# A change to a kernel

A Trainium2 kernel in raw Bass. Each change is traced through the code before it is run; then its result is given, and at the end why.

## The inputs

From the reference program:

~~~python
D_MODEL = 1024
BATCH = 1
SEQ = 512
DEPTH = 1
CHUNK = 64
MIX_WIDTH = D_MODEL
CONV_W = MIX_WIDTH // 2
LRU_W = MIX_WIDTH - CONV_W
N_CONV_HEADS = 8
N_LRU_HEADS = 8
CONV_HD = CONV_W // N_CONV_HEADS
LRU_HD = LRU_W // N_LRU_HEADS
SHORT_CONV_K = 3
LRU_CONV_K = 4
LRU_C = 8.0
N_IN = 3 * CONV_W + 2 * LRU_W
PEER_HEADS = 8
PEER_TOPK = 16
N_KEYS = 128
N_EXPERTS = N_KEYS * N_KEYS
PEER_DK = 128
PEER_DK_HALF = PEER_DK // 2
PEER_BLOCK = 128
EPS = 1e-6
MIX_WIDTH_2 = D_MODEL
MOBA_WIDTH = MIX_WIDTH_2 // 2
MOBA_HEAD_DIM = 64
MOBA_HEADS = MOBA_WIDTH // MOBA_HEAD_DIM
MOBA_BLOCK = 256
MOBA_TOPK = 3
QUERY_CHUNK = 128
GDN_WIDTH = MIX_WIDTH_2 - MOBA_WIDTH
GDN_HEAD_DIM = 128
GDN_HEADS = GDN_WIDTH // GDN_HEAD_DIM
GDN_CONV = 4
GDN_CHUNK = 64
IN_SPLITS = (MOBA_WIDTH,) * 4 + (GDN_WIDTH,) * 4 + (GDN_HEADS, GDN_HEADS)
IN_WIDTH = sum(IN_SPLITS)
RMS_EPS = 1e-6
NEG_INF = -1e30
_drawn_inputs = setup_inputs
def setup_inputs(seed=0):
    out = dict(first_inputs(seed))
    for name, value in second_inputs(seed + 1).items():
        if name != "x":
            out[name + "_2"] = value
    return out
def setup_inputs(seed=0):
    import zlib
    import numpy as np
    out = dict(_drawn_inputs(seed))
    spreads = {}
    factors = {'norm1_g': 3.989, 'b_r': 8.0, 'b_i': 8.0, 'gn_a': 7.615, 'gn_b': 7.588, 'norm2_g': 5.241}
    for name, (base, spread) in spreads.items():
        noise = np.random.default_rng([zlib.crc32(name.encode()), seed]).standard_normal(out[name].shape)
        drawn = base * np.exp(spread * noise) if base else spread * noise
        out[name] = __import__('jax').numpy.asarray(drawn.astype(out[name].dtype))
    for name, factor in factors.items():
        out[name] = (out[name] * factor).astype(out[name].dtype)
    return out
~~~

## The kernel

This version passes the check below. Parts that the changes do not touch are left out, as marked.

~~~python
from contextlib import ExitStack
import concourse.bass as bass
from concourse import mybir
P = 128
D = 1024
KC = D // P
T = 512
TB = T // P
F32 = mybir.dt.float32
F32R = mybir.dt.float32r
U32 = mybir.dt.uint32
ALU = mybir.AluOpType
# ... lines 13 to 15 left out
HEADS = 8
TOPK = 16
N_KEYS = 128
LOWEST = -3.0e38
RAW = 4
SPLIT = 2
U_IN = 0
U_OUT = U_IN + 20
U_Q = U_OUT + 8
U_EU = U_Q + 8
U_EV = U_EU + N_KEYS
U_IN2 = U_EV + N_KEYS
U_OUT2 = U_IN2 + 32
U_END = U_OUT2 + 8
QUAD = 4
WT = 32
# ... lines 32 to 37 stand in the diff
                  ("cbb", 4), ("br", 4), ("bi", 4), ("lam", 4), ("gdn", 1),
                  ("caw", 12), ("cbw", 16), ("c2w", 48), ("bada", 48), ("c", 8), ("alog", 4), ("dtb", 4)):
# ... lines 40 to 87 left out
        for what, tb in (("M", 0), ("M", 1), ("X", 0), ("M", 2), ("X", 1), ("M", 3), ("X", 2), ("X", 3)):
# ... lines 89 to 112 left out
    while len([st for st in steps if st[0] == "pv"]) < MH * TB:
# ... lines 114 to 165 left out
        self.eng, self.sem, self.n, self.at = eng, sem, 0, None
    def post(self, ins):
        ins.then_inc(self.sem, 1)
        self.n += 1
        return self.n
    def wait(self):
        self.eng.wait_ge(self.sem, self.n if self.at is None else self.at + self.n)
    def link(self, ins):
        self.post(ins)
        self.wait()
def build(nc, A, out):
    with ExitStack() as ctx:
        def sb(name, shape, dt=F32):
            return ctx.enter_context(nc.sbuf_tensor(name, shape, dt))
        def sem(name):
            return ctx.enter_context(nc.semaphore(name))
        PS = ctx.enter_context(nc.psum_tensor("PS", [P, 8, 512], F32))
        xres = sb("xres", [P, KC, T])
        act_hi = sb("act_hi", [P, KC, T], F32R)
        act_lo = sb("act_lo", [P, KC, T], F32R)
        raw = sb("raw", [P, RAW, D])
        w_hi = sb("w_hi", [P, SPLIT, D], F32R)
        w_lo = sb("w_lo", [P, SPLIT, D], F32R)
        ident = sb("ident", [P, P])
        ones = sb("ones", [P, P])
        upper = sb("upper", [P, P])
        iota = sb("iota", [P, P])
# ... lines 193 to 198 left out
        def region(name, start, *shape, dt=None):
            n = 1
            for s in shape:
                n *= s
            assert start + n <= ARENA, (name, start + n)
            used[name] = (start, start + n)
            ap = arena[:, start:start + n]
            if dt is not None:
                ap = ap.bitcast(dt)
            if len(shape) == 2:
                ap = ap.rearrange("p (a b) -> p a b", a=shape[0])
            if len(shape) == 3:
                ap = ap.rearrange("p (a b c) -> p a b c", a=shape[0], b=shape[1])
            return ap
# ... lines 213 to 244 left out
        halves = region("halves", 29848, 1, P)[:, 0, :]
# ... lines 246 to 256 stand in the diff
        topv = region("topv", 18688, 16, TOPK)
        topi = region("topi", 18944, 16, TOPK, dt=U32)
        topf = region("topf", 19200, 16, TOPK)
        bestv = region("bestv", 23312, TB * HEADS, TOPK)
        bestp = region("bestp", 19584, HEADS, TOPK, dt=U32)
        pick = region("pick", 19712, 2, 128, dt=U32)
# ... lines 263 to 272 stand in the diff
        IT = region("IT", 8192, TB, 512)
        Dm = region("Dm", 10240, TB, 512)
        DTm = region("DTm", 12288, TB, 512)
# ... lines 276 to 291 left out
        L = region("L", 22528, 3, 512)
# ... lines 293 to 318 left out
        def h4(ap):
# ... lines 320 to 327 stand in the diff
        ada_used = sem("ada_used")
# ... lines 329 to 331 left out
        raw_in = [sem(f"raw_in{i}") for i in range(RAW)]
        pool_made = sem("pool_made")
        pool_chain = sem("pool_chain")
        hi_split = sem("hi_split")
        lo_split = sem("lo_split")
        unit_done = sem("unit_done")
# ... lines 338 to 348 left out
        dve_chain = sem("dve_chain")
# ... lines 350 to 366 left out
        score_sb = sem("score_sb")
        ex_in = sem("ex_in")
        ex_out = sem("ex_out")
        routed_ready = sem("routed_ready")
        route_ps = sem("route_ps")
        route_sb = sem("route_sb")
        gelu_done = sem("gelu_done")
        gel_st = [sem("gel_st0"), sem("gel_st1")]
        hot_ready = sem("hot_ready")
        gate_ps = sem("gate_ps")
        gate_sb = sem("gate_sb")
        gate_st = [sem("gate_st0"), sem("gate_st1")]
# ... lines 379 to 384 stand in the diff
        bank_full = [sem(f"bank_full{b}") for b in range(2, 6)]
# ... lines 386 to 456 left out
        def full(ins, *name):
            ins.then_inc(bank_full[JOBS[name] % 4], 1)
        def freed(ins, *name):
            ins.then_inc(bank_free[JOBS[name] % 4], 1)
        block = ctx.enter_context(nc.Block())
        NQ = N_KEYS // QUAD
# ... lines 463 to 466 left out
        Y_SCALE = (13, 16, 17, 18, 19, 20, 20, 20)
# ... lines 468 to 475 stand in the diff
            if u < 8:
                return "gr", u - 4
            return ("xa", "gc", "gb")[(u - 8) % 3], (u - 8) // 3
        @block.sync
# ... lines 480 to 486 stand in the diff
                    if i >= 4:
                        sp_.wait_ge(ada_used, i - 3)
                    sp_.dma_start(ada_w[:, i % 4, :], A["w_ada"][h][:, 2048 * (i % 2):2048 * (i % 2) + 2048]
                                  ).then_inc(ada_in[i % 4], 16)
            sp_.dma_start(cols[:, :], A["cols"]).then_inc(consts_in, 16)
            ada_half(0)
            sp_.dma_start(xres[:, :, :], A["x"].rearrange("(c p) t -> p c t", p=P)).then_inc(x_in, 16)
            ada_half(1)
            sp_.dma_start(ba_w, A["w_ba"]).then_inc(ba_in, 16)
# ... lines 496 to 521 left out
            def quad(i, b):
                sp_.dma_start(gate_q[:, b, :], gates_d[i].rearrange("a p c n -> (a p) (c n)") if not isinstance(i, int)
                              else gates_d[i].rearrange("p c n -> p (c n)")).then_inc(gq_in[b], 16)
                sp_.dma_start(gel_q[:, b, :], gel_d[i].rearrange("a p c n -> (a p) (c n)") if not isinstance(i, int)
                              else gel_d[i].rearrange("p c n -> p (c n)")).then_inc(eq_in[b], 16)
            def expert_u(first, r):
                for k in range(RAW):
                    sp_.wait_ge(lo_split, r * RAW + (U_EU + first + k - RAW + 1))
                    sp_.dma_start(raw[:, k, :], A["expert_u"][bass.ds(r * RAW + (first + k), 1)].rearrange(
                        "a p n -> (a p) n")).then_inc(raw_in[k], 16)
            ahead = N2 + 8
# ... lines 533 to 539 stand in the diff
            with sp_.Fori(0, (N_KEYS - ahead) // RAW) as r:
                expert_u(ahead, r)
            for k in range(RAW):
                unit(U_EV + k, A["expert_v"][k])
            for b in range(2):
                sp_.wait_ge(gel_st[b], 16 * (N_KEYS // 4))
# ... lines 546 to 552 stand in the diff
                    quad(bass.ds(r * 2 + (b + 2), 1), b)
            for k in range(QUAD):
                unit(U_EV + N_KEYS - QUAD + k, A["expert_v"][N_KEYS - QUAD + k])
            for w in range(32):
                unit(U_IN2 + w, A["w_in2"][w])
            for w in range(8):
                if w == 2:
                    sp_.wait_ge(pv_done, MH * TB)
                    sp_.wait_ge(wu_ready, TB)
# ... lines 562 to 567 left out
        def _(pool):
# ... lines 569 to 593 left out
            def lower(u, k, r=None):
                at = (lambda v: v) if r is None else (lambda v: r + v)
                pool.wait_ge(hi_split, at(u + 1))
                pool.tensor_tensor(w_lo[:, k % SPLIT, :], raw[:, k % RAW, :], w_hi[:, k % SPLIT, :].bitcast(F32),
                                   ALU.subtract).then_inc(lo_split, 1)
# ... lines 599 to 616 left out
            for n in range(LEVELS):
# ... lines 618 to 621 left out
                                              pattern=[[-2 * b, P // (2 * b)], [0, b]], channel_multiplier=1))
# ... lines 623 to 631 stand in the diff
                pool.wait_ge(sq_ready, 24 + i + 1)
                if i > 1:
                    pool.wait_ge(sq_added, i - 1)
                pool.tensor_tensor(xsq, sq[:, 0, :] if i == 1 else xsq, sq[:, i % 2, :], ALU.add).then_inc(sq_added, 1)
            for st in STEPS2:
# ... lines 637 to 645 left out
                if kind == "mask":
                    if n == 0 and tb == 0:
                        pool.wait_ge(at_ready, TB)
# ... lines 649 to 651 left out
                    pool.tensor_tensor(h4(AO[:, tb % 2, :]), h4(AT[:, tb, :]),
# ... lines 653 to 665 stand in the diff
                mm.then_inc(unit_done, 1)
            def squares(first, count, index, mat):
                for c in range(count):
                    square_sum(first, c, count, index, mat)
            def square_sum(first, c, count, index, mat):
                if index >= 2 and c == 0:
                    pe.wait_ge(rms_ready, index - 1)
                pe.wait_ge(sq_ready, first + c + 1)
                mm = pe.matmul(PS[:, 6 + index % 2, :], mat[:, :], sq[:, (first + c) % 2, :],
# ... lines 675 to 679 left out
            def ada_half(h):
                pe.wait_ge(ada_acc, h + 1)
                for n in range(4):
                    mm = pe.matmul(PS[:, 5, 4 * h + n:4 * h + n + 1], acc[:, h % 2, n * P:(n + 1) * P], ones[:, 0:1],
# ... lines 684 to 736 left out
            for c in range(8):
# ... lines 738 to 741 left out
                linear(U_Q + c, U_Q + c, (U_Q + c) % 3, split=16 if c == 0 else None)
                if U_Q + c in ADA_AFTER:
                    ada_half(ADA_AFTER[U_Q + c])
# ... lines 745 to 764 stand in the diff
                    pe.wait_ge(gate_sb, at(g - 3))
                pe.wait_ge(hot_ready, at(g + 1))
                for t in range(GROUP):
                    s = (GROUP * k + t) % ONEHOT
                    mm = pe.matmul(PS[:, 2 + k % 4, t * P:(t + 1) * P], hot_i[:, s, :], hot_j[:, s, :],
                                   start=True, stop=True)
                mm.then_inc(gate_ps, 1)
# ... lines 772 to 786 stand in the diff
                        for n in range(3):
                            mm = pe.transpose(PS[:, 2, n * P:(n + 1) * P], routed_sb[tb][:, n, :], ident[:, :])
                        mm.then_inc(route_ps, 1)
# ... lines 790 to 794 left out
            with pe.Fori(0, (N2 - N1) // 8 - 1) as r:
                for k in range(8):
                    both(8 + k, r * 8, r * 16)
# ... lines 798 to 822 stand in the diff
                wait_free(pe, *name)
                for h in range(GH):
                    mm = pe.matmul(PS[:, b, h * P:(h + 1) * P], lhs(h), rhs(h), start=True, stop=True)
                full(mm, *name)
            def both_sums(i, c):
# ... lines 828 to 830 left out
                mm = pe.matmul(PS[:, 7, :], fin2[:, c, :], sq[:, i % 2, :], start=(i == 0), stop=(i == KC - 1))
                mm.then_inc(sq_used, 1)
# ... lines 833 to 838 left out
            def turned(name, src, n=4):
                b = bank(*name)
                wait_free(pe, *name)
                for h in range(n):
                    mm = pe.transpose(PS[:, b, h * P:(h + 1) * P], src(h), ident[:, :])
# ... lines 844 to 973 left out
        def _(act):
            chain = Chain(act, act_chain)
            def upper_part(u, k, r=None):
                at = (lambda v: v) if r is None else (lambda v: r + v)
                if r is None:
                    act.wait_ge(raw_in[k % RAW], 16 * (u // RAW + 1))
                else:
                    act.wait_ge(raw_in[k % RAW], r * (16 // RAW) + 16 * (u // RAW + 1))
                if r is not None or u >= SPLIT:
                    act.wait_ge(unit_done, at(u - SPLIT + 1))
                act.activation(w_hi[:, k % SPLIT, :], raw[:, k % RAW, :], ACT.Copy).then_inc(hi_split, 1)
# ... lines 985 to 1071 left out
            for c in range(8):
                act.wait_ge(unit_done, U_Q + c + 1)
                upper_part(U_Q + c + SPLIT, U_Q + c + SPLIT)
                act.activation(qT[:, c, :], PS[:, (U_Q + c) % 3, :], ACT.Copy).then_inc(q_sb, 1)
            for n in range(TB * 4):
# ... lines 1077 to 1082 stand in the diff
                upper_part(U_EU + u + SPLIT, k + SPLIT, r)
                b = (k // 2) % 2
                if not first and k % 2 == 0:
                    if r is None:
# ... lines 1087 to 1100 stand in the diff
                    store_gel(u, u, 0)
            with act.Fori(0, N1 // QUAD - 1) as r:
                for k in range(4):
                    expert_act(4 + k, k, r * 4)
                    if k % 2:
# ... lines 1106 to 1112 stand in the diff
            def gate_copy(g, k, b, r=None):
                at = (lambda v: v) if r is None else (lambda v: r + v)
                act.wait_ge(gate_ps, at(g + 1))
                t0 = (GROUP * k) % WT
                act.activation(stage_w[:, b, :].rearrange("p (j t) -> p j t", t=WT)[:, :, t0:t0 + GROUP],
                               PS[:, 2 + k % 4, :].rearrange("p (t j) -> p j t", t=GROUP), ACT.Copy).then_inc(gate_sb, 1)
            def eight(r=None):
                for k in range(8):
# ... lines 1121 to 1128 left out
                    if r is not None and k % 4 == 0:
                        act.wait_ge(gate_st[b], r * 16 + 16)
                    for g in (2 * k, 2 * k + 1):
                        gate_copy(g + (0 if r is None else 16), g, b, rg)
                    if k % 4 == 3:
                        n = 8 * (b + 1) + (0 if r is None else 16)
                        act.wait_ge(gate_sb, n if r is None else r * 16 + n)
                        if r is None:
                            dst = gates_d[:, :, b, :].rearrange("q p n -> p q n")
                        else:
# ... lines 1139 to 1145 stand in the diff
            with act.Fori(0, (N_KEYS - N2) // QUAD) as r:
                for k in range(QUAD):
# ... lines 1148 to 1156 stand in the diff
            for i, c in enumerate(X_ORDER):
                act.wait_ge(x_ready, 8 + i + 1)
                act.activation(act_hi[:, c, :], xres[:, c, :], ACT.Copy, scale=fgain[:, c:c + 1]).then_inc(ahi_ready, 1)
# ... lines 1160 to 1167 left out
            for st in STEPS2:
# ... lines 1169 to 1217 left out
                if kind == "tokens":
                    wait_full(act, "kt", tb)
                    act.wait_ge(tok_dve, tb + 1)
                    for h in range(GH):
                        ins = act.activation(cv[:, 4 + h, t], PS[:, bank("kt", tb), h * P:(h + 1) * P], ACT.Copy,
                                             scale=egcum[:, 32 + 4 * tb + h:33 + 4 * tb + h])
# ... lines 1224 to 1227 left out
                if kind == "solve":
# ... lines 1229 to 1231 left out
                    act.activation(AT[:, tb, :], PS[:, bank("u", tb), :], ACT.Copy).then_inc(wu_ready, 1)
                    act.wait_ge(wu_ready, tb + 1)
                    freed(act.nop(), "u", tb)
                if kind == "scan":
                    wait_full(act, "o", tb)
                    act.activation(otok[:, :, t], h4(PS[:, bank("o", tb), :]), ACT.Copy).then_inc(o_ready, 1)
                    act.wait_ge(o_ready, tb + 1)
                    freed(act.nop(), "o", tb)
# ... lines 1240 to 1246 stand in the diff
                if kind == "gsquare":
                    if n == 0:
                        act.wait_ge(bank_full[JOBS[("o", 0)] % 4], JOBS[("o", 0)] // 4 + 1)
                    for h in range(GH):
                        if n:
                            act.wait_ge(gsq_ready, 4 * (n - 1) + h + 1)
                        act.activation(gscratch[:, h, :], otok[:, h, t], ACT.Square,
                                       accum_out=gsum[:, 4 * n + h:4 * n + h + 1]).then_inc(gsq_ready, 1)
                if kind == "groot":
                    own = slice(0, 12) if n == 0 else slice(12, 16)
                    act.wait_ge(gsq_ready, own.stop)
                    act.activation(grms[:, own], gsum[:, own], ACT.Sqrt, bias=eps, scale=1.0 / P).then_inc(g_root, 1)
                if kind == "logits":
                    act.wait_ge(nm_ready, n + 1)
                    w = (n % 4 + 1) * P
                    act.activation(L[:, n % 3, 0:w], L[:, n % 3, 0:w], ACT.Exp, bias=nmax[:, n:n + 1],
                                   accum_out=psum_[:, n:n + 1]).then_inc(e_ready, 1)
# ... lines 1264 to 1278 left out
        def _(dve):
# ... lines 1280 to 1438 left out
            def add_square(c):
                dve.wait_ge(sq_ready, 16 + c + 1)
                if c:
                    dve.wait_ge(sq_used, 16 + c)
                    ins = v.tensor_tensor(rms[:, 0, :], rms[:, 0, :], sq[:, c % 2, :], ALU.add)
                else:
                    dve.wait_ge(rinv_ready, 9)
                    ins = v.tensor_copy(rms[:, 0, :], sq[:, 0, :])
                ins.then_inc(sq_used, 1)
            for c in range(8):
# ... lines 1449 to 1455 left out
                dve.wait_ge(unit_done, U_OUT + c + 1)
                v.scalar_tensor_tensor(out=xres[:, c, :], in0=PS[:, (U_OUT + c) % 3, :], scalar=ada[:, 16 + c:17 + c],
                                       in1=xres[:, c, :], op0=ALU.mult, op1=ALU.add).then_inc(x_ready, 1)
# ... lines 1459 to 1463 left out
            for h in (10, 11):
# ... lines 1465 to 1480 stand in the diff
                        chain.link(v.max(topv[:, n, 0:8], s))
# ... lines 1482 to 1511 left out
                v.tensor_tensor(bv, bv, zt.unsqueeze(2).to_broadcast([P, HEADS, TOPK]), ALU.subtract).then_inc(ex_in, 1)
                chain.link(v.tensor_copy(pickf[:, :, :], pick[:, :, :]))
                tf = topf[:, :, :].rearrange("p (h c) k -> p h c k", c=2)
                for c in range(2):
                    e3 = eq.rearrange("p (n a) -> p n a", a=16)
                    chain.link(v.tensor_tensor(e3, pickf[:, c, :].unsqueeze(2).to_broadcast([P, 128, 16]),
                                               iota16.unsqueeze(1).to_broadcast([P, 128, 16]), ALU.is_equal))
                    for h in range(HEADS):
                        eh = eq[:, 256 * h:256 * h + 256].rearrange("p (n a) -> p n a", a=16)
# ... lines 1521 to 1576 stand in the diff
                chain.post(v.tensor_scalar(fin2[:, c, :], ones[:, :], fsq[:, c:c + 1], None, ALU.mult))
            chain.wait()
            dve.nop().then_inc(fg_ready, 1)
            dve.wait_ge(fg_ready, 1)
            dve.wait_ge(unit_done, U_IN2)
# ... lines 1582 to 1587 stand in the diff
                    c = X_ORDER[i - 1]
                    dve.wait_ge(x_ready, 8 + i)
                    dve.wait_ge(ahi_ready, 24 + i)
                    v.scalar_tensor_tensor(out=act_lo[:, c, :], in0=xres[:, c, :], scalar=fgain[:, c:c + 1],
                                           in1=act_hi[:, c, :].bitcast(F32), op0=ALU.mult,
                                           op1=ALU.subtract).then_inc(alo_ready, 1)
# ... lines 1594 to 1614 left out
            for st in STEPS2:
# ... lines 1616 to 1737 left out
                if kind == "X":
# ... lines 1739 to 1745 left out
                    if n < LEVELS - 1:
                        freed(dve.nop(), "x", n, tb)
                    freed(dve.nop(), "xt", n, tb)
# ... lines 1749 to 1755 stand in the diff
                    per_head(VB[:, tb % 2, :], ("vt", tb), beta, 4 * tb)
                    chain.wait()
                    freed(dve.nop(), "kt", tb)
                    freed(dve.nop(), "vt", tb)
                    dve.nop().then_inc(tok_dve, 1)
                if kind == "read" and tb:
                    wait_full(dve, "ws", tb)
                    v.tensor_tensor(M1[:, tb % 2, :], AT[:, tb, :], PS[:, bank("ws", tb), :], ALU.subtract).then_inc(vn_ready, 1)
# ... lines 1764 to 1842 left out
def units(w, order=None):
# ... lines 1844 to 1847 left out
def kernel(**inputs):
# ... lines 1849 to 1854 left out
    e = {
# ... lines 1856 to 1861 left out
        "w_i": a["w_i"][0],
# ... lines 1863 to 1868 stand in the diff
    e["w_out2"] = units(a["w_out_2"][0])
    e["w_ba"] = w2[:, 4096:].reshape(KC, P, 8).transpose(1, 0, 2).reshape(P, 64)
    vectors = dict(n1=a["norm1_g"], n2=a["norm2_g"], fin=a["final_g"], pre2=a["norm_pre_w_2"], post2=a["norm_post_w_2"],
                   gn=_np.concatenate([a["gn_a"], a["gn_b"]], axis=-1), cbb=a["conv_b_b"], br=a["b_r"], bi=a["b_i"],
# ... lines 1873 to 1884 left out
~~~

## The check

Each version is built for the chip and then run in the instruction-level simulator with its race detector on. The run must end, and the outputs must be finite and agree with the reference within bounds. A version can fail by a data race, a semaphore race, a deadlock, NaN or inf, wrong values, a read of memory that it has not written, or a refusal by the build. The simulator fills memory that was never written with NaN and refuses most reads of bytes that still belong to an earlier tile. The race detector takes semaphore waits and drains, with what follows from them, as order. Queue order serves between TensorE's matmuls and transposes, except in the row-tile case below; on another engine it does not order a compute instruction's write after an earlier compute instruction's read, whatever the distance. It also counts as data races, when nothing orders them, two engines on one PSUM bank and 32-partition quadrant, reads included; two matmuls from different row tiles of one tiling mode into one bank and quadrant; and two Pool instructions in which different Q7 cores both read or both write the same 16 partitions, the cores being counted from each operand's start partition. A wait on an engine's compute instruction covers its earlier compute instructions. Most reads of SBUF or PSUM bytes last written under another tensor's name are refused, padding included.

## Change 1, to the kernel above

~~~diff
--- before.py
+++ after.py
@@ -32,6 +32,11 @@
 GROUP = 4
 ONEHOT = 16
 TOK_PER_UNIT = 8
+TD = 384
+GT = TD // P
+TB_ORDER = (3, 0, 1, 2)
+RING = 6
+SLOTS = 128
 COLS = {}
 _n = 0
 for _name, _k in (("n1", 8), ("n2", 8), ("fin", 8), ("pre2", 8), ("post2", 8), ("gn", 8),
@@ -246,11 +251,16 @@
         ba_w = region("ba_w", 29976, 1, 64)[:, 0, :]
         S = region("S", 0, TB * HEADS * 2, N_KEYS)
         stage_w = region("stage_w", 0, 2, N_KEYS * WT)
+        htok = region("htok", 24600, 1, D)[:, 0, :]
+        hsum = region("hsum", 25624, KC, P)
+        vacc = region("vacc", 25624, 1, D)[:, 0, :]
+        rows = [region(f"rows{i}", at, 1, D)[:, 0, :] for i, at in
+                enumerate((26648, 29592, 16384, 17408, 14336, 15360))]
         qT = region("qT", 8192, HEADS, T)
         hot_i = region("hot_i", 8192, ONEHOT, P)
         hot_j = region("hot_j", 8192 + ONEHOT * P, ONEHOT, P)
         keys = region("keys", 12288, HEADS, 256)
-        gel = region("gel", 12288, 2, 1024)
+        gel = region("gel", 12288, 2, 2 * TD)
         cand = region("cand", 14336, HEADS, 256)
         eq = region("eq", 16384, 2048, 1)[:, :, 0]
         rep = region("rep", 18432, 1, 256)[:, 0, :]
@@ -263,10 +273,14 @@
         pickf = region("pickf", 19968, 2, 128)
         zs = region("zs", 23824, 2, TB * HEADS)
         routed_sb = [region(f"routed{i}", 20240 + 384 * i, 3, 128) for i in range(TB)]
-        routeT = region("routeT", 21776, 3, T)
-        gate_q = region("gate_q", 0, 2, 2048)
-        gel_q = region("gel_q", 4096, 2, 2048)
-        craw = region("craw", 14336, 2, 512)
+        routeT = region("routeT", 21776, 3, TD)
+        row_f = region("row_f", 22928, 1, 128)[:, 0, :]
+        row_i = region("row_i", 23056, 1, 128, dt=U32)[:, 0, :]
+        dots = region("dots", 23888, 1, SLOTS)[:, 0, :]
+        dgel = region("dgel", 24016, 1, SLOTS)[:, 0, :]
+        gate_q = region("gate_q", 0, 2, QUAD * TD)
+        gel_q = region("gel_q", 3072, 2, QUAD * TD)
+        craw = region("craw", 8192, 2, TD)
         cv = region("cv", 0, 12, T)
         th2 = region("th2", 6144, 2, T)
         AT = region("AT", 6144, TB, 512)
@@ -320,8 +334,8 @@
             return ap.rearrange("p (h n) -> p h n", h=GH)
         def dram(name, shape):
             return nc.dram_tensor(name, shape, F32).ap()
-        gates_d = dram("gates_d", [N_KEYS // QUAD, P, T // WT, QUAD * WT])
-        gel_d = dram("gel_d", [N_KEYS // QUAD, P, QUAD, T])
+        gates_d = dram("gates_d", [N_KEYS // QUAD, P, TD // WT, QUAD * WT])
+        gel_d = dram("gel_d", [N_KEYS // QUAD, P, QUAD, TD])
         consts_in = sem("consts_in")
         x_in = sem("x_in")
         ada_in = [sem(f"ada_in{i}") for i in range(4)]
@@ -379,6 +393,18 @@
         gq_in = [sem("gq_in0"), sem("gq_in1")]
         eq_in = [sem("eq_in0"), sem("eq_in1")]
         craw_ready = sem("craw_ready")
+        hsum_ready = sem("hsum_ready")
+        htok_ps = sem("htok_ps")
+        htok_ready = sem("htok_ready")
+        rows_known = sem("rows_known")
+        rows_got = [sem(f"rows_got{i}") for i in range(RING)]
+        rows_used = sem("rows_used")
+        dots_gelu = sem("dots_gelu")
+        dots_ready = sem("dots_ready")
+        coef_ready = sem("coef_ready")
+        vacc_ready = sem("vacc_ready")
+        tail_done = sem("tail_done")
+        dve_lo = sem("dve_lo")
         chi_ready = sem("chi_ready")
         clo_ready = sem("clo_ready")
         done_out = sem("done_out")
@@ -468,8 +494,30 @@
         GATE_BANKS = ((3, 4), (6, 7))
         X_ORDER = (6, 7, 0, 1, 2, 3, 4, 5)
         GATES = 5
-        N1 = 48
-        N2 = N1 + T // TOK_PER_UNIT
+        N1 = 64
+        N2 = N1 + TD // TOK_PER_UNIT
+        DOTS_IN_U = [(3 * d) // 2 for d in range(64)]
+        DOTS_AFTER = 20
+        DOTS_IN_V = [v // 2 for v in range(SLOTS - 64 - DOTS_AFTER)]
+        SUMS_FROM, SUMS_TO = 30, 126
+        SUMS_IN_V = [SUMS_FROM + (SUMS_TO - SUMS_FROM) * d // SLOTS for d in range(SLOTS)]
+        def slot_unit(s):
+            if s < 64:
+                return N1 + DOTS_IN_U[s] // 2 - 1
+            if s < 64 + DOTS_AFTER:
+                return N2 + 2 * (s - 64) // 3
+            if s < SLOTS:
+                return N_KEYS + DOTS_IN_V[s - 64 - DOTS_AFTER] - 3
+            return N_KEYS + SUMS_IN_V[s - SLOTS] - 3
+        def lowered(u):
+            if u < U_EV:
+                return lo_split, u + 1
+            if u < U_IN2:
+                n = u - U_EV
+                if n % 4 == 3:
+                    return dve_lo, n // 4 + 1
+                return lo_split, U_EV + 3 * (n // 4) + n % 4 + 1
+            return lo_split, u + 1 - N_KEYS // 4
         def z_of(u):
             if u < 4:
                 return "xr", u
@@ -480,7 +528,7 @@
         def _(sp_):
             def unit(u, src):
                 if u >= RAW:
-                    sp_.wait_ge(lo_split, u - RAW + 1)
+                    sp_.wait_ge(*lowered(u - RAW))
                 sp_.dma_start(raw[:, u % RAW, :], src).then_inc(raw_in[u % RAW], 16)
             def ada_half(h):
                 for i in (2 * h, 2 * h + 1):
@@ -533,7 +581,7 @@
             with sp_.Fori(0, ahead // RAW) as r:
                 expert_u(0, r)
             for b in range(2):
-                sp_.wait_ge(gate_st[b], 16 * (T // WT // 2))
+                sp_.wait_ge(gate_st[b], 16 * (TD // WT // 2))
                 sp_.wait_ge(gel_st[b], 16 * 2)
             quad(0, 0)
             quad(1, 1)
@@ -546,7 +594,10 @@
             with sp_.Fori(0, NQ // 2 - 1) as r:
                 for b in range(2):
                     for k in range(QUAD):
-                        sp_.wait_ge(lo_split, r * 8 + (U_EV + 4 * b + k + 1))
+                        if k < 3:
+                            sp_.wait_ge(lo_split, r * 6 + (U_EV + 3 * b + k + 1))
+                        else:
+                            sp_.wait_ge(dve_lo, r * 2 + (b + 1))
                         sp_.dma_start(raw[:, k, :], A["expert_v"][bass.ds(r * 8 + (4 * b + k + 4), 1)].rearrange(
                             "a p n -> (a p) n")).then_inc(raw_in[k], 16)
                     sp_.wait_ge(craw_ready, r * 8 + 4 * (b + 1))
@@ -623,9 +674,24 @@
                 chain.link(pool.affine_select(out=odd, in_=odd, compare_op=ALU.is_ge, fill=0.0, base=b - 1,
                                               pattern=[[2 * b, P // (2 * b)], [0, b]], channel_multiplier=-1))
             pool.nop().then_inc(pool_made, 1)
-            with pool.Fori(0, (U_IN2 - U_EU) // RAW) as r:
-                for k in range(RAW):
-                    lower(U_EU + k, k, r * RAW)
+            pool.nop()
+            def fetch(s):
+                if s == 0:
+                    pool.wait_ge(rows_known, 1)
+                if s >= RING:
+                    pool.wait_ge(rows_used, s - RING + 1)
+                table = A["expert_u_rows"] if s < SLOTS else A["expert_v"].rearrange("j i n -> (j i) n")
+                pool.indirect_dma_start(out=rows[s % RING], out_offset=None, in_=table,
+                                        in_offset=bass.IndirectOffsetOnAxis(ap=row_i[:, s % SLOTS:s % SLOTS + 1], axis=0)
+                                        ).then_inc(rows_got[s % RING], 16)
+            fetched = 0
+            for n in range(2 * N_KEYS):
+                if n < N_KEYS or n % 4 != 3:
+                    lower(U_EU + n, n)
+                while n > N1 and fetched < 2 * SLOTS and slot_unit(fetched) <= n + 3:
+                    fetch(fetched)
+                    fetched += 1
+            assert fetched == 2 * SLOTS
             for u in range(U_IN2, U_IN2 + SPLIT):
                 lower(u, u)
             for i in range(1, KC):
@@ -653,13 +719,16 @@
                                        masks[:, n, :].unsqueeze(1).to_broadcast([P, GH, P]), ALU.mult).then_inc(ao_ready, 1)
         @block.tensor
         def _(pe):
-            def linear(u, k, bank, r=None, split=None, order=range(KC), between=None):
-                pe.wait_ge(lo_split, u + 1 if r is None else r + (u + 1))
+            def linear(u, k, bank, r=None, split=None, order=range(KC), between=None, n_tok=T):
+                if r is None:
+                    pe.wait_ge(*lowered(u))
+                else:
+                    pe.wait_ge(lo_split, r + (u + 1))
                 for i, c in enumerate(order):
                     if split is not None:
                         pe.wait_ge(alo_ready, split + i + 1)
                     for n, (w, x) in enumerate(((w_hi, act_hi), (w_lo, act_hi), (w_hi, act_lo))):
-                        mm = pe.matmul(PS[:, bank, :], w[:, k % SPLIT, c * P:(c + 1) * P], x[:, c, :],
+                        mm = pe.matmul(PS[:, bank, 0:n_tok], w[:, k % SPLIT, c * P:(c + 1) * P], x[:, c, 0:n_tok],
                                        start=(i == 0 and n == 0), stop=(i == KC - 1 and n == 2))
                     if between:
                         between(i, c)
@@ -745,20 +814,24 @@
             pe.wait_ge(q_sb, 8)
             pe.wait_ge(keys_in, 32)
             for n in range(TB * 4):
-                tb, hp = n // 4, n % 4
+                tb, hp = TB_ORDER[n // 4], n % 4
                 if n >= 2:
                     pe.wait_ge(score_sb, n - 1)
                 for e in range(2):
                     mm = pe.matmul(PS[:, 3 + n % 2, 256 * e:256 * e + 256], qT[:, 2 * hp + e, tb * P:(tb + 1) * P],
                                    keys[:, 2 * hp + e, :], start=True, stop=True)
                 mm.then_inc(score_ps, 1)
+            pe.wait_ge(hsum_ready, 1)
+            for c in range(KC):
+                mm = pe.transpose(PS[:, 6 + c // 4, (c % 4) * P:(c % 4 + 1) * P], hsum[:, c, :], ident[:, :])
+            mm.then_inc(htok_ps, 1)
             pe.wait_ge(q_sb, 8)
             for k in range(2):
-                linear(U_EU + k, k, k)
+                linear(U_EU + k, k, k, n_tok=TD)
             with pe.Fori(0, (N1 - 2) // 2) as r:
                 for k in range(2):
                     pe.wait_ge(gelu_done, r * 2 + (k + 1))
-                    linear(U_EU + 2 + k, k, k, r * 2)
+                    linear(U_EU + 2 + k, k, k, r * 2, n_tok=TD)
             def gate_group(g, k, r=None, first=False):
                 at = (lambda v: v) if r is None else (lambda v: r + v)
                 if not first:
@@ -772,15 +845,15 @@
             def both(k, r_u, r_g):
                 at = N1 + k
                 pe.wait_ge(gelu_done, at - 1 if r_u is None else r_u + (at - 1))
-                linear(U_EU + at, k, k % 2, r_u)
+                linear(U_EU + at, k, k % 2, r_u, n_tok=TD)
                 for g in (2 * k, 2 * k + 1):
                     gate_group(g, g, r_g)
             for k in range(8):
                 if k < 2:
                     pe.wait_ge(gelu_done, N1 + k - 1)
-                    linear(U_EU + N1 + k, k, k)
+                    linear(U_EU + N1 + k, k, k, n_tok=TD)
                 if k == 0:
-                    for tb in range(TB):
+                    for tb in range(GT):
                         pe.wait_ge(routed_ready, tb + 1)
                         if tb:
                             pe.wait_ge(route_sb, tb)
@@ -798,25 +871,33 @@
             with pe.Fori(0, (N_KEYS - N2) // 2) as r:
                 for k in range(2):
                     pe.wait_ge(gelu_done, r * 2 + (N2 + k - 1))
-                    linear(U_EU + N2 + k, k, k, r * 2)
+                    linear(U_EU + N2 + k, k, k, r * 2, n_tok=TD)
             def experts(b, k, r=None, start=False, stop=False):
-                at = (lambda v: v) if r is None else (lambda v: r + v)
-                pe.wait_ge(lo_split, at(U_EV + b + 1))
+                at = (lambda v: v) if r is None else (lambda v: r * 4 + v)
+                if k == 3:
+                    pe.wait_ge(dve_lo, b // 4 + 1 if r is None else r + (b // 4 + 1))
+                else:
+                    n = U_EV + 3 * (b // 4) + k + 1
+                    pe.wait_ge(lo_split, n if r is None else r * 3 + n)
                 pe.wait_ge(clo_ready, at(b + 1))
                 for c in range(KC):
                     for n, (w, x) in enumerate(((w_hi, act_hi), (w_lo, act_hi), (w_hi, act_lo))):
-                        mm = pe.matmul(PS[:, c, :], w[:, k % SPLIT, c * P:(c + 1) * P], x[:, k % 2, :],
+                        mm = pe.matmul(PS[:, c, 0:TD], w[:, k % SPLIT, c * P:(c + 1) * P], x[:, k, 0:TD],
                                        start=(start and n == 0), stop=(stop and n == 2), skip_group_check=True)
                 mm.then_inc(unit_done, 1)
             pe.wait_ge(gelu_done, N_KEYS)
-            pe.wait_ge(gate_sb, T // GROUP)
-            experts(0, 0, start=True)
-            experts(1, 1)
-            with pe.Fori(0, N_KEYS // 2 - 2) as r:
-                for k in range(2):
-                    experts(2 + k, k, r * 2)
-            experts(N_KEYS - 2, 0)
-            experts(N_KEYS - 1, 1, stop=True)
+            pe.wait_ge(gate_sb, TD // GROUP)
+            pe.wait_ge(htok_ready, 2)
+            for k in range(4):
+                experts(k, k, start=(k == 0))
+            with pe.Fori(0, N_KEYS // 4 - 2) as r:
+                for k in range(4):
+                    experts(4 + k, k, r)
+            for k in range(4):
+                experts(N_KEYS - 4 + k, k, stop=(k == 3))
+            pe.wait_ge(vacc_ready, 1)
+            for c in range(KC):
+                pe.transpose(PS[:, c, TD:T], vacc[:, c * P:(c + 1) * P], ident[:, :]).then_inc(tail_done, 1)
             pe.wait_ge(pool_made, 4)
             def heads(name, lhs, rhs, at=None):
                 b = bank(*name)
@@ -1077,6 +1158,9 @@
                 act.wait_ge(score_ps, n + 1)
                 act.activation(S[:, 4 * n:4 * n + 4, :].rearrange("p a b -> p (a b)"), PS[:, 3 + n % 2, :],
                                ACT.Copy).then_inc(score_sb, 1)
+            for b in range(2):
+                act.wait_ge(htok_ps, 1)
+                act.activation(htok[:, 512 * b:512 * b + 512], PS[:, 6 + b, :], ACT.Copy).then_inc(htok_ready, 1)
             def expert_act(u, k, r=None, first=False):
                 at = (lambda v: v) if r is None else (lambda v: r + v)
                 act.wait_ge(unit_done, at(U_EU + u + 1))
@@ -1087,14 +1171,14 @@
                         act.wait_ge(gel_st[b], 16 * (u // 4))
                     else:
                         act.wait_ge(gel_st[b], r * 4 + 16 * (u // 4))
-                act.activation(gel[:, b, 512 * (k % 2):512 * (k % 2) + 512], PS[:, k % 2, :], ACT.Gelu).then_inc(gelu_done, 1)
+                act.activation(gel[:, b, TD * (k % 2):TD * (k % 2) + TD], PS[:, k % 2, 0:TD], ACT.Gelu).then_inc(gelu_done, 1)
             def store_gel(u, k, quad_index, r=None):
                 b = (k // 2) % 2
                 act.wait_ge(gelu_done, u + 1 if r is None else r + (u + 1))
                 dst = gel_d[quad_index]
                 dst = dst.rearrange("p c n -> p (c n)") if isinstance(quad_index, int) else \
                     dst.rearrange("a p c n -> (a p) (c n)")
-                act.dma_start(dst[:, 1024 * b:1024 * b + 1024], gel[:, b, :]).then_inc(gel_st[b], 16)
+                act.dma_start(dst[:, 2 * TD * b:2 * TD * (b + 1)], gel[:, b, :]).then_inc(gel_st[b], 16)
             for u in range(4):
                 expert_act(u, u, first=True)
                 if u % 2:
@@ -1106,7 +1190,7 @@
                         store_gel(4 + k, k, bass.ds(r + 1, 1), r * 4)
             act.wait_ge(ex_in, TB)
             act.activation(bestv[:, :, :], bestv[:, :, :], ACT.Exp).then_inc(ex_out, 1)
-            for tb in range(TB):
+            for tb in range(GT):
                 act.wait_ge(route_ps, tb + 1)
                 act.activation(routeT[:, :, tb * P:(tb + 1) * P], PS[:, 2, 0:384].rearrange("p (a b) -> p a b", a=3),
                                ACT.Copy).then_inc(route_sb, 1)
@@ -1139,7 +1223,7 @@
                             dst = gates_d[:, :, bass.ds(r * 2 + (b + 2), 1), :].rearrange("q p a n -> p q (a n)")
                         act.dma_start(dst, stage_w[:, b, :].rearrange("p (q n) -> p q n", n=QUAD * WT)
                                       ).then_inc(gate_st[b], 16)
-            act.wait_ge(routed_ready, TB)
+            act.wait_ge(routed_ready, GT)
             eight()
             with act.Fori(0, (N2 - N1) // 8 - 1) as r:
                 eight(r)
@@ -1148,9 +1232,15 @@
                     expert_act(N2 + k, k, r * 4)
                     if k % 2:
                         store_gel(N2 + k, k, bass.ds(r + N2 // QUAD, 1), r * 4)
-            with act.Fori(0, N_KEYS // 4 - 1) as r:
+            before = DOTS_IN_V[-1] // 4 + 1
+            with act.Fori(0, before) as r:
                 for k in range(4):
                     upper_part(U_EV + 2 + k, k + 2, r * 4)
+            act.wait_ge(rows_used, SLOTS)
+            act.activation(dgel[:, :], dots[:, :], ACT.Gelu).then_inc(dots_gelu, 1)
+            with act.Fori(0, N_KEYS // 4 - 1 - before) as r:
+                for k in range(4):
+                    upper_part(U_EV + 4 * before + 2 + k, k + 2, r * 4)
             for u in range(N_KEYS - 2, N_KEYS + SPLIT):
                 upper_part(U_EV + u, u)
             act.wait_ge(fg_ready, 1)
@@ -1240,7 +1330,7 @@
                 if kind == "values":
                     wait_full(act, "av", tb)
                     if tb == 0:
-                        act.wait_ge(lo_split, U_OUT2)
+                        act.wait_ge(*lowered(U_OUT2 - 1))
                     act.activation(avt[:, tb, :], PS[:, bank("av", tb), :], ACT.Copy).then_inc(avt_ready, 1)
                     act.wait_ge(avt_ready, tb + 1)
                     freed(act.nop(), "av", tb)
@@ -1465,16 +1555,19 @@
                 weighted(h)
             dve.wait_ge(ada_done, 12)
             chain.link(v.tensor_tensor(ada[:, 40:48], PS[:, 5, 40:48], col("bada", 40, 8), ALU.add))
+            own = slice(TD, T)
+            v.tensor_tensor(hsum[:, :, :], act_hi[:, :, own].bitcast(F32), act_lo[:, :, own].bitcast(F32),
+                            ALU.add).then_inc(hsum_ready, 1)
             iota16 = iota[:, 0:16]
-            for tb in range(TB):
-                if tb:
+            for p, tb in enumerate(TB_ORDER):
+                if p:
                     chain.wait()
                 for h in range(HEADS):
                     if h % 2 == 0:
-                        dve.wait_ge(score_sb, 4 * tb + h // 2 + 1)
+                        dve.wait_ge(score_sb, 4 * p + h // 2 + 1)
                     for c in range(2):
                         n = 2 * h + c
-                        s = S[:, 16 * tb + n, :]
+                        s = S[:, 16 * p + n, :]
                         r = rep[:, 128 * c:128 * c + 128]
                         if h:
                             dve.wait_ge(dve_chain, chain.n - 5)
@@ -1521,56 +1614,96 @@
                         chain.post(v.tensor_tensor(eh, eh, tf[:, h, c, :].unsqueeze(1).to_broadcast([P, 16, 16]), ALU.mult))
                     chain.wait()
                     chain.link(v.tensor_reduce(routed_sb[tb][:, c, :], e3, AX_X, ALU.add))
+            chain.link(v.tensor_scalar(row_f, routed_sb[GT][:, 1, :], float(N_KEYS), None, ALU.mult))
+            chain.link(v.tensor_tensor(row_f, row_f, routed_sb[GT][:, 0, :], ALU.add))
+            v.tensor_copy(row_i, row_f).then_inc(rows_known, 1)
             dve.wait_ge(ex_out, 1)
             chain.link(v.tensor_reduce(zs[:, 0, :], bestv[:, :, :], AX_X, ALU.add))
             chain.link(v.reciprocal(zs[:, 1, :], zs[:, 0, :]))
-            for tb in range(TB):
+            own = slice(HEADS * GT, HEADS * GT + HEADS)
+            chain.post(v.tensor_tensor(routed_sb[GT][:, 2, :].rearrange("p (h k) -> p h k", h=HEADS), bestv[:, own, :],
+                                       zs[:, 1, own].unsqueeze(2).to_broadcast([P, HEADS, TOPK]), ALU.mult))
+            for tb in range(GT):
                 own = slice(HEADS * tb, HEADS * tb + HEADS)
                 v.tensor_tensor(routed_sb[tb][:, 2, :].rearrange("p (h k) -> p h k", h=HEADS), bestv[:, own, :],
                                 zs[:, 1, own].unsqueeze(2).to_broadcast([P, HEADS, TOPK]), ALU.mult).then_inc(routed_ready, 1)
-            def hot(g, r=None, rt=None, first=False):
-                if not first:
-                    dve.wait_ge(gate_ps, g - 3 if r is None else r + (g - 3))
-                for t in range(GROUP):
-                    tok = GROUP * g + t
-                    s = tok % ONEHOT
-                    at = slice(tok, tok + 1) if r is None else bass.ds(rt + tok, 1)
-                    v.tensor_scalar(hot_i[:, s, :], iota[:, :], routeT[:, 0, at], None, ALU.is_equal)
-                    ins = v.tensor_scalar(hot_j[:, s, :], iota[:, :], routeT[:, 1, at], routeT[:, 2, at],
-                                          ALU.is_equal, ALU.mult)
-                ins.then_inc(hot_ready, 1)
-            dve.wait_ge(route_sb, TB)
-            for g in range(4):
-                hot(g, first=True)
-            with dve.Fori(0, T // GROUP // 4 - 1) as r:
-                for g in range(4):
-                    hot(4 + g, r * 4, r * 16)
-            def weigh(b, q, kq, r=None, first=False):
-                at = (lambda n: n) if r is None else (lambda n: r + n)
+            def hot(g):
+                if g >= 4:
+                    dve.wait_ge(gate_ps, g - 3)
+                at = slice(GROUP * g, GROUP * g + GROUP)
+                s = slice(GROUP * g % ONEHOT, GROUP * g % ONEHOT + GROUP)
+                numbers = iota[:, :].unsqueeze(1).to_broadcast([P, GROUP, P])
+                def each(n):
+                    return routeT[:, n, at].unsqueeze(2).to_broadcast([P, GROUP, P])
+                chain.post(v.tensor_tensor(hot_j[:, s, :], numbers, each(1), ALU.is_equal))
+                chosen = chain.n
+                chain.post(v.tensor_tensor(hot_i[:, s, :], numbers, each(0), ALU.is_equal))
+                dve.wait_ge(dve_chain, chosen)
+                v.tensor_tensor(hot_j[:, s, :], hot_j[:, s, :], each(2), ALU.mult).then_inc(hot_ready, 1)
+            def row_dot(s):
+                dve.wait_ge(rows_got[s % RING], 16 * (s // RING + 1))
+                v.tensor_tensor_reduce(out=rows[s % RING], in0=rows[s % RING], in1=htok, scale=1.0, scalar=0.0,
+                                       op0=ALU.mult, op1=ALU.add, accum_out=dots[:, s:s + 1]).then_inc(rows_used, 1)
+            def row_sum(k):
+                s = SLOTS + k
+                dve.wait_ge(rows_got[s % RING], 16 * (s // RING + 1))
+                if k:
+                    dve.wait_ge(rows_used, s)
+                    v.scalar_tensor_tensor(out=vacc, in0=rows[s % RING], scalar=dots[:, k:k + 1], in1=vacc,
+                                           op0=ALU.mult, op1=ALU.add).then_inc(rows_used, 1)
+                else:
+                    dve.wait_ge(coef_ready, 1)
+                    v.tensor_scalar(vacc, rows[s % RING], dots[:, 0:1], None, ALU.mult).then_inc(rows_used, 1)
+            dve.wait_ge(route_sb, GT)
+            dve.wait_ge(htok_ready, 2)
+            done = 0
+            for g in range(TD // GROUP):
+                hot(g)
+                while done < 64 and DOTS_IN_U[done] == g:
+                    row_dot(done)
+                    done += 1
+            for s in range(64, 64 + DOTS_AFTER):
+                row_dot(s)
+            def weigh(b, q, kq):
                 k = b % 2
-                if not first:
-                    dve.wait_ge(clo_ready, at(b - 1))
+                if b >= 2:
+                    dve.wait_ge(clo_ready, b - 1)
                 g = gate_q[:, q, :].rearrange("p (c j t) -> p c j t", j=QUAD, t=WT)[:, :, kq, :]
-                e = gel_q[:, q, 512 * kq:512 * kq + 512].rearrange("p (c t) -> p c t", t=WT)
+                e = gel_q[:, q, TD * kq:TD * kq + TD].rearrange("p (c t) -> p c t", t=WT)
                 v.tensor_tensor(craw[:, k, :].rearrange("p (c t) -> p c t", t=WT), g, e, ALU.mult).then_inc(craw_ready, 1)
-                dve.wait_ge(craw_ready, at(b + 1))
-                dve.wait_ge(unit_done, U_EV if first else at(U_EV + b - 1))
-                v.tensor_copy(act_hi[:, k, :], craw[:, k, :]).then_inc(chi_ready, 1)
-                dve.wait_ge(chi_ready, at(b + 1))
-                v.tensor_tensor(act_lo[:, k, :], craw[:, k, :], act_hi[:, k, :].bitcast(F32),
+                dve.wait_ge(craw_ready, b + 1)
+                dve.wait_ge(unit_done, max(U_EV, U_EV + b - 3))
+                v.tensor_copy(act_hi[:, b % 4, 0:TD], craw[:, k, :]).then_inc(chi_ready, 1)
+                dve.wait_ge(chi_ready, b + 1)
+                v.tensor_tensor(act_lo[:, b % 4, 0:TD], craw[:, k, :], act_hi[:, b % 4, 0:TD].bitcast(F32),
                                 ALU.subtract).then_inc(clo_ready, 1)
-            dve.wait_ge(gate_ps, T // GROUP)
-            for q in range(2):
-                dve.wait_ge(gq_in[q], 16)
-                dve.wait_ge(eq_in[q], 16)
-                for kq in range(QUAD):
-                    weigh(4 * q + kq, q, kq, first=(4 * q + kq < 2))
-            with dve.Fori(0, NQ // 2 - 1) as r:
-                for q in range(2):
-                    dve.wait_ge(gq_in[q], r * 16 + 32)
-                    dve.wait_ge(eq_in[q], r * 16 + 32)
-                    for kq in range(QUAD):
-                        weigh(8 + 4 * q + kq, q, kq, r * 8)
+            def lower_one(n):
+                dve.wait_ge(hi_split, U_EV + n + 1)
+                v.tensor_tensor(w_lo[:, n % SPLIT, :], raw[:, n % RAW, :], w_hi[:, n % SPLIT, :].bitcast(F32),
+                                ALU.subtract).then_inc(dve_lo, 1)
+            dve.wait_ge(gate_ps, TD // GROUP)
+            done, summed = 64 + DOTS_AFTER, 0
+            for b in range(N_KEYS + 2):
+                if b < N_KEYS:
+                    q = b // QUAD % 2
+                    if b % QUAD == 0:
+                        dve.wait_ge(gq_in[q], 16 * (b // 8 + 1))
+                        dve.wait_ge(eq_in[q], 16 * (b // 8 + 1))
+                    weigh(b, q, b % QUAD)
+                if b >= 2 and (b - 2) % 4 == 3:
+                    lower_one(b - 2)
+                if b == SUMS_FROM:
+                    dve.wait_ge(dots_gelu, 1)
+                    v.tensor_tensor(dots[:, :], dgel[:, :], routed_sb[GT][:, 2, :], ALU.mult).then_inc(coef_ready, 1)
+                while done < SLOTS and DOTS_IN_V[done - 64 - DOTS_AFTER] == b:
+                    row_dot(done)
+                    done += 1
+                while summed < SLOTS and SUMS_IN_V[summed] == b:
+                    row_sum(summed)
+                    summed += 1
+            assert done == SLOTS and summed == SLOTS
+            dve.wait_ge(rows_used, 2 * SLOTS)
+            dve.nop().then_inc(vacc_ready, 1)
             chain.post(v.tensor_tensor(fgain, col("fin", 0, 8), col("pre2", 0, 8), ALU.mult))
             chain.link(v.tensor_tensor(fsq, col("fin", 0, 8), col("fin", 0, 8), ALU.mult))
             for c in range(KC):
@@ -1582,6 +1715,7 @@
             for i in range(9):
                 if i < 8:
                     c = X_ORDER[i]
+                    dve.wait_ge(tail_done, c + 1)
                     v.scalar_tensor_tensor(out=xres[:, c, :], in0=PS[:, c, :], scalar=ada[:, 40 + c:41 + c],
                                            in1=xres[:, c, :], op0=ALU.mult, op1=ALU.add).then_inc(x_ready, 1)
                 if i:
@@ -1749,7 +1883,7 @@
                     dve.nop().then_inc(d_ready, 1)
                 if kind == "tokens":
                     if tb == 0:
-                        dve.wait_ge(lo_split, U_OUT2 + 2)
+                        dve.wait_ge(*lowered(U_OUT2 + 1))
                     if tb >= 2:
                         wait_full(dve, "u", tb - 2)
                     per_head(KB[:, tb % 2, :], ("kt", tb), bge, 4 * tb)
@@ -1863,6 +1997,7 @@
         "keys": a["sub_keys"][0].transpose(1, 3, 0, 2),
         "expert_u": a["expert_u"][0].reshape(N_KEYS, N_KEYS, KC, P).transpose(1, 3, 2, 0).reshape(N_KEYS, P, D),
         "expert_v": a["expert_v"][0].reshape(N_KEYS, N_KEYS, D).transpose(1, 0, 2),
+        "expert_u_rows": a["expert_u"][0].reshape(N_KEYS, N_KEYS, D).transpose(1, 0, 2).reshape(-1, D),
     }
     w2 = a["w_in_2"][0]
     e["w_in2"] = units(w2[:, :4096], [4 * b + m for b in (4, 5, 6, 0, 1, 2, 3, 7) for m in range(4)])
~~~

### Trace

1. The diff, hunk by hunk.
 - Constants: TD=384, GT=3, TB_ORDER=(3,0,1,2), RING=6, SLOTS=128.
 - Regions: new htok, hsum, vacc, six `rows` buffers, row_f, row_i, dots, dgel. gel, routeT, gate_q, gel_q and craw are resized or moved, and the DRAM scratch narrows to TD.
 - Semaphores: hsum_ready, htok_ps, htok_ready, rows_known, rows_got[6], rows_used, dots_gelu, dots_ready, coef_ready, vacc_ready, tail_done, dve_lo.
 - Schedule: N1=64, N2=112; the DOTS/SUMS tables, `slot_unit` and `lowered`.
 - Sync: waits follow `lowered`, gate_st waits use TD, and the V loop splits lo_split/dve_lo.
 - Pool: the `lower` loop is unrolled, with row gathers between its trips.
 - PE: `linear` narrowed to 384 columns, scores in TB_ORDER, hsum transposes into banks 6 and 7, `experts` in fours, transposes of vacc into columns 384:512 of all banks.
 - ACT: htok copies, 384-wide Gelu, one Gelu over dots, and an extra split of the V loop.
 - DVE: hsum, row indices, `hot` over four tokens, `row_dot`, `row_sum`, `weigh` unrolled, `lower_one`, tail_done wait.
 - Host: `expert_u_rows`.

2. Region arithmetic. routeT is 21776+1152=22928, where row_f starts. row_i ends at 23184, below bestv at 23312. dots is 23888..24016 and dgel ends at 24144, below htok at 24600. gel ends at 13824, below rows4 at 14336. craw is 8192..8960, on top of hot_i; `dve.wait_ge(gate_ps, TD // GROUP)` puts all 96 one-hot groups before it. rows2..5 cover eq and cand, whose last DVE reads precede the `rows_known` increment, and fetch 0 waits for that. rows1 (29592..30616) covers halves and ba_w; their readers and ARENA are in left-out lines, so no claim is made about them.

3. Indices. row_f = routed[1]*128 + routed[0], i.e. j*128+i. `expert_v` is transposed to [j, i, n] and `expert_u_rows` flattens [j, i]; both tables match. For the scores, ACT writes S at 4*n with n=4p+hp and DVE reads `S[:, 16 * p + n, :]`. These agree for p=0 (tb=3) and p=3 (tb=2).

4. hsum. It reads act_lo, written by DVE itself; a chain.link on `ada[:, 40:48]` stands just before it, and a wait on a DVE instruction covers the earlier ones. PE waits hsum_ready, ACT waits htok_ps, and the dots wait `htok_ready, 2`. Closed by those waits.

5. Unit numbers: U_OUT=20, U_Q=28, U_EU=36, U_EV=164, U_IN2=292. Gate stores: 384/32=12 chunks, six per buffer, so gate_st reaches 96, which equals 16*(12//2). `eight` runs once plus (48//8 - 1)=5 trips, six in all, two chunks each.

6. Pool now does two in-order jobs. Can a fetch's wait hold back a lowering that its own release depends on? `fetch(s)` waits `rows_used >= s - 5`, and Pool issues nothing later until that holds. A fetch occurs once `slot_unit(s) <= n + 3`, after `lower(U_EU + n, n)`.
 First trip, n=65: slot_unit(s)=63+floor(1.5s)//2 must be at most 68, so s=0..7. s=7 needs rows_used 2, i.e. row_dot(1) after hot(1). hot needs route_sb 3, which needs PE's unit 64, already lowered. Progress is possible.

7. Middle trips in U. A fetch s at trip n has DOTS[s] up to 2(n-60)+1. It needs row_dot(s-6), at about nine groups earlier, group 2n-128, whose `gate_ps` wait reaches group 2n-132, the first of unit n-2. That unit is already lowered, so the ring clears here. For s=64..83: s=70 comes at n=113 and needs row_dot(64), which follows hot(95); that needs group 91, unit 64+45=109. Also clear.

8. The boundary from U to V. For s>=84, slot_unit = 128 + DOTS_IN_V[s-84] - 3, with DOTS_IN_V = 0,0,1,1,2,2,3,3,...
 - s=84,85: 125, at n=122.
 - s=86,87: 126, at n=123.
 - s=88,89: 127, at n=124. s=89 needs rows_used 84.
 - s=90: 128, at n=125. It needs `rows_used >= 90 - 6 + 1 = 85`.
 Before the V loop DVE performs 64 dots between the hot groups and 20 after them: exactly 84 increments. The 85th is row_dot(84).

9. Where does row_dot(84) stand? In `for b in range(N_KEYS + 2)`, at b=0 the code calls `weigh(b, q, b % QUAD)` first, and only then `while done < SLOTS and DOTS_IN_V[...] == b: row_dot(done)`. Inside weigh(0) DVE executes `dve.wait_ge(unit_done, max(U_EV, U_EV + b - 3))`, i.e. unit_done >= 164. So row_dot(84) cannot issue until 164 units have completed on PE.

10. Can unit_done reach 164? It counts units in order: ACT waits `unit_done, at(U_EU + u + 1)` for expert u, so 164 requires expert u=127. That `linear` waits `lowered(163)` = `lo_split >= 164`. Below U_EV only Pool's `lower` increments lo_split in the printed code; the DVE's `lower_one` uses dve_lo and also comes later, first at b=5. With Pool standing in the n=125 trip, the increments are 36 + 126 = 162. Units 126 and 127 are not lowered.

11. The cycle, then. Pool waits in fetch(90) for rows_used 85. DVE waits in weigh(0) for unit_done 164. PE finishes unit_done 162 and waits for lo_split 163. lo_split 163 is Pool's next `lower`, behind the fetch. Could an earlier trip bring s=90 past the wait, or a looser start free it? rows_used starts at 0 and row_dot is its only early writer; row_sum comes from b=30 on. A larger delay in any engine changes nothing: 84 is the ceiling before weigh(0). The floor `max(U_EV, ...)` is what breaks the pattern: for later b the need is only U_EV+b-3, while at b=0 it jumps to 164.

12. Remaining places, briefly. PE `experts` counts: k=3 waits dve_lo b//4+1, others U_EV+3*(b//4)+k+1, agreeing with `lowered`. act_hi slots rotate by four, and unit_done >= U_EV+b-3 guards reuse. ACT `before`=21//4+1=6. tail_done guards columns 384:512 against the residual read. None of these run before the stall.

13. Weighing. The rows1 overlap is undecided by printed lines. The cycle of step 11 holds on every schedule and comes at the last U units, before any V matmul. The forecast is that the run stops with Pool, DVE and PE waiting on one another.

Verdict before the run: it deadlocks (chance of passing: 4 in 100).

### Result

The version deadlocked.

~~~text
DeadlockException: Deadlock detected!
simulate(): machine quiescent with 47 timeline(s) still parked — deadlock:
  core 0 I-11066: parked on SemWait { wait: SyncWait { sync_type: semaphore, id: 118, ant_name: Some("unit_done"), wait_mode: sem_ge_imm, wait_value: Some(164), wait_reg: None }, receive_overhead_ns: 7 }
  core 0 I-1286: parked on SemWait { wait: SyncWait { sync_type: semaphore, id: 177, ant_name: Some("rows_used"), wait_mode: sem_ge_imm, wait_value: Some(85), wait_reg: None }, receive_overhead_ns: 8 }
  core 0 I-296: parked on SemWait { wait: SyncWait { sync_type: semaphore, id: 117, ant_name: Some("lo_split"), wait_mode: sem_ge_imm, wait_value: Some(163), wait_reg: None }, receive_overhead_ns: 0 }
  core 0 I-4301: parked on SemWait { wait: SyncWait { sync_type: semaphore, id: 117, ant_name: Some("lo_split"), wait_mode: sem_ge_reg, wait_value: None, wait_reg: Some("PE_tmp_4298") }, receive_overhead_ns: 29 }
[cut]
~~~

## Trying a fix

Steps 8 to 11 found this cycle: Pool is parked on `rows_used` 85, DVE on `unit_done` 164 and PE on `lo_split` 163. A repair must keep fetch 90 behind the lowering of expert unit 127; shifting `slot_unit` for the V dots by two trips does so.

~~~diff
--- before.py
+++ after.py
@@ -508,5 +508,5 @@
                 return N2 + 2 * (s - 64) // 3
             if s < SLOTS:
-                return N_KEYS + DOTS_IN_V[s - 64 - DOTS_AFTER] - 3
+                return N_KEYS + DOTS_IN_V[s - 64 - DOTS_AFTER] - 1
             return N_KEYS + SUMS_IN_V[s - SLOTS] - 3
         def lowered(u):
~~~

Fetch 90 now comes at n=127, after `lo_split` can reach 164; fetch 89, at n=126, needs only the 84 available increments. In V a dot fetch stands four trips before its `row_dot`, and its ring wait needs only units already lowered. Fetches stay in slot order, and `assert fetched == 2 * SLOTS` still holds. The risk is a race or wrong value the stall hid, such as the `rows1` overlap or a left-out `lo_split` wait. Chance of passing: 77 in 100.

The patched version passed the check.

The pass confirms that moving the V dot fetches cures the stall; no chip ran it. It gives up two trips of fetch lead. "A repair must keep fetch 90 behind" overstates: running `row_dot(84)` to `row_dot(87)` ahead of `weigh(0)` could also serve (not run). Swapping `row_dot` and `weigh` inside each trip would not: fetch 92, at n=126, needs `rows_used` 87, and `row_dot(86)`, at b=1, would still stand behind `weigh(0)`. "PE on `lo_split` 163" misreads the message: its 163 is an immediate, likely SP's `unit(U_EV + 2)`, while the wait through `PE_tmp_4298` prints no value. By the code PE also needs 163.

## Why change 1 failed

The deciding rule, from the code and the message: an engine's stream stands at an unmet semaphore wait, so nothing behind that wait can release it. Before the change Pool's loop over these units contained only `lower`, which waited for no row work on DVE. The Trainium skill's page on debugging hangs lists unsatisfiable waits as a usual cause, so a chip would hang too (not run).

The trace in hindsight. Steps 8 to 11 decided it, and the run of the failing version bears out their cycle.

Step 11 has one false phrase: "for later b the need is only U_EV+b-3". The `max` keeps 164 at b = 1 and b = 2 as well, where the expression alone gives 162 and 163; from b = 3 on the two agree. The cycle at b = 0 is unaffected.

Step 2 left the `rows1` overlap open because its readers and ARENA are in left-out lines. The patched version leaves that region unchanged and passes the simulator, which settles the doubt for the checker only.

To carry over. When gathers that wait for buffer slots are put into an in-order stream that also feeds another engine, check for each slot that its previous consumer can finish without anything that stands behind the wait in that stream, above all where the consumer's loop changes phase.
